# A change to a kernel

A Trainium2 kernel in Tile for eight cores. Each change is traced through the code before it is run; then its result is given, and at the end why.

## The inputs

From the reference program:

~~~python
D_MODEL = 1024
BATCH = 1
SEQ = 1024
DEPTH = 1
ATT_HEADS = 8
ATT_HEAD_DIM = D_MODEL // ATT_HEADS // 2
ATT_V_DIM = 2 * ATT_HEAD_DIM
ATT_WIDTH = ATT_HEADS * ATT_V_DIM
Q_BLOCK = 128
SSM_WIDTH = D_MODEL // 2
SSM_GROUP = 16
SSM_GROUPS = SSM_WIDTH // SSM_GROUP
SSM_STATE = 64
DT_MIN = 1e-3
DT_MAX = 1e-1
N_BRANCHES = 2
SPLIT_SIZES = [ATT_WIDTH] * 4 + [SSM_WIDTH] * 2 + [D_MODEL] * N_BRANCHES
IN_WIDTH = sum(SPLIT_SIZES)
EPS = 1e-5
kernel_name = 'hybrid_diffattn_s5_gated_block'
_first_inputs = setup_float32
_narrow_inputs = setup_float32
~~~

The reference program's inputs, by name, type and shape, before any split over the cores:

~~~text
x: bfloat16 [1, 1024, 1024]
norm_g: bfloat16 [1, 1024]
w_in: bfloat16 [1, 1024, 7168]
lambda_q1: bfloat16 [1, 64]
lambda_k1: bfloat16 [1, 64]
lambda_q2: bfloat16 [1, 64]
lambda_k2: bfloat16 [1, 64]
subln_g: bfloat16 [1, 128]
w_o_att: bfloat16 [1, 1024, 1024]
ssm_lambda_re: bfloat16 [1, 32, 64]
ssm_lambda_im: bfloat16 [1, 32, 64]
ssm_log_dt: bfloat16 [1, 32]
ssm_b_re: bfloat16 [1, 32, 64, 16]
ssm_b_im: bfloat16 [1, 32, 64, 16]
ssm_c_re: bfloat16 [1, 32, 16, 64]
ssm_c_im: bfloat16 [1, 32, 16, 64]
ssm_d: bfloat16 [1, 32, 16]
w_glu: bfloat16 [1, 512, 512]
b_glu: bfloat16 [1, 512]
w_o_ssm: bfloat16 [1, 512, 1024]
w_out: bfloat16 [1, 1024, 1024]
final_g: bfloat16 [1024]
~~~

## The kernel

This version passes the check below. Parts that the changes do not touch are left out, as marked.

~~~python
import functools
import math
import numpy as np
import concourse.bass as bass
from concourse import mybir
from concourse.kernels.custom_comms.operand import DstId, remote_transfer
from concourse.libnrt import PhysicalAddress, get_dma_mask_from_physical, logical_to_physical_core_id
BF = mybir.dt.bfloat16
F32 = mybir.dt.float32
HF = mybir.dt.float16
I32 = mybir.dt.int32
OP = mybir.AluOpType
AF = mybir.ActivationFunctionType
AX = mybir.AxisListType
CORES = [list(range(8))]
P = 128
EPS = 1e-5
RG = ("core_a", "core_b", "hbm")
MAGIC = 12582912.0
# ... lines 20 to 32 left out
def routes(lg, node):
    first = lg - lg % 8
    cores = [logical_to_physical_core_id(first + r, node, trn_type="TRN2") for r in range(8)]
    me = cores[lg % 8]
    allowed = [get_dma_mask_from_physical(me, d) for d in cores]
# ... lines 38 to 43 left out
    for d in cores:
        pa = PhysicalAddress.from_phys(d)
        ids.append(DstId(rid=pa.rid, pnc=pa.pnc))
    return lg % 8, ids, pair, allowed
def scatter(tc, cc, sem, parts):
    for arm in tc.SwitchCoreId([mybir.EngineType.Pool]):
        rank, ids, pair, _ = routes(arm.logical, arm.node_id_4)
        tr = []
        for r in range(8):
            src, dst = parts(rank, r)
            tr.append(remote_transfer(dst_ids=[ids[r]], dma_engine_mask=pair[r], remote_sem=sem.sem, src=src, dst=dst))
        cc.remote_dma_fused(tr)
def kernel(tc, ins, outs):
    nc = tc.nc
    out = outs[0]
    V, S, G, T = nc.vector, nc.scalar, nc.gpsimd, nc.tensor
    D = nc.sync
    pid = nc.partition_id()
    slopes = nc.inline_tensor(
        np.array([[2.0 ** -(h + 1)] for h in range(8)], dtype=np.float32), name="alibi_slopes"
    )
    u_dr = nc.dram_tensor("u_chunks", [P, 512], BF)
    y_dr = nc.dram_tensor("y_rows", [1024, 64], BF)
    from contextlib import ExitStack
    with ExitStack() as es:
        cp = es.enter_context(tc.tile_pool(name="const", bufs=1))
        wk = es.enter_context(tc.tile_pool(name="work", bufs=2))
        wk3 = es.enter_context(tc.tile_pool(name="work3", bufs=3))
        sp = es.enter_context(tc.tile_pool(name="ssm", bufs=1))
        E = mybir.EngineType
# ... lines 74 to 79 stand in the diff
        w_in = ins["w_in"][0].rearrange("(t p) n -> p t n", p=P)
        wqk = cp.tile([P, 8, 256], BF, name="wqk", tag="wqk")
        wvz = cp.tile([P, 8, 256], BF, name="wvz")
        wuz = cp.tile([P, 8, 128], BF, name="wuz")
        wg = cp.tile([P, 8, 256], BF, name="wg")
        off128 = pid * 128
        off64 = pid * 64
        def load_w(dst, base, n=128):
            D.dma_start(out=dst, in_=w_in[:, :, bass.ds((off128 if n == 128 else off64) + base, n)])
        lre = cp.tile([P, 2], BF, name="lre")
        lim = cp.tile([P, 2], BF, name="lim")
        ldt = cp.tile([P, 2], BF, name="ldt")
        g8 = cp.tile([8, P], BF, name="g8")
# ... lines 93 to 99 stand in the diff
        S.dma_start(out=g8[:], in_=ins["norm_g"][0].rearrange("(t p) -> t p", p=P))
        for i in range(4):
            D.dma_start(out=xt[:, i, :], in_=x3[:, i, :])
        load_w(wqk[:, :, 0:128], 0)
        load_w(wqk[:, :, 128:256], 1024)
        for i in range(4, 8):
            D.dma_start(out=xt[:, i, :], in_=x3[:, i, :])
        load_w(wuz[:, :, 0:64], 4096, 64)
        load_w(wuz[:, :, 64:128], 4608, 64)
        load_w(wvz[:, :, 0:128], 2048)
        load_w(wvz[:, :, 128:256], 3072)
        bre = cp.tile([P, 2, 16], BF, name="bre")
        bim = cp.tile([P, 2, 16], BF, name="bim")
        cnat = cp.tile([64, 2, 2, 64], BF, name="cnat")
        dcol = cp.tile([16, 4], BF, name="dcol")
        D.dma_start(out=bre[:], in_=ins["ssm_b_re"][0].rearrange("(q g) p h -> (g p) q h", g=2))
        D.dma_start(out=bim[:], in_=ins["ssm_b_im"][0].rearrange("(q g) p h -> (g p) q h", g=2))
        for ri, nm in enumerate(("ssm_c_re", "ssm_c_im")):
            D.dma_start(out=cnat[:, ri, 0, :], in_=ins[nm][0].rearrange("g h p -> (g h) p"))
        D.dma_start(out=dcol[:], in_=ins["ssm_d"][0].rearrange("g h -> h g"), allow_slow_non_contiguous=True)
        sublb = cp.tile([P, 128], BF, name="sublb")
        D.dma_start(out=sublb[:], in_=ins["subln_g"][0].partition_broadcast(P))
        lamv = cp.tile([P, 4, 64], BF, name="lamv")
        for k, nm in enumerate(("lambda_q1", "lambda_k1", "lambda_q2", "lambda_k2")):
            D.dma_start(out=lamv[:, k, :], in_=ins[nm][0].partition_broadcast(P))
        load_w(wg[:, :, 0:128], 5120)
        load_w(wg[:, :, 128:256], 6144)
        bgl = cp.tile([P, 4], BF, name="bgl")
        D.dma_start(out=bgl[:], in_=ins["b_glu"][0].rearrange("(t p) -> p t", p=P), allow_slow_non_contiguous=True)
        w_o = cp.tile([P, 8, 1024], BF, name="w_o")
        w_glu = cp.tile([P, 4, 512], BF, name="w_glu")
        w_os = cp.tile([P, 4, 1024], BF, name="w_os")
        w_out = cp.tile([P, 8, 1024], BF, name="w_out")
        xres = cp.tile([P, 1024], BF, name="xres")
        fgb = cp.tile([P, 1024], BF, name="fgb")
        def load_late():
            D.dma_start(out=w_glu[:], in_=ins["w_glu"][0].rearrange("(t p) n -> p t n", p=P))
            D.dma_start(out=w_os[:], in_=ins["w_o_ssm"][0].rearrange("(t p) n -> p t n", p=P))
            D.dma_start(out=w_o[:], in_=ins["w_o_att"][0].rearrange("(t p) n -> p t n", p=P))
# ... lines 139 to 146 stand in the diff
        wz = cp.tile([P, 512], BF, name="wz")
# ... lines 148 to 164 stand in the diff
        NA = NE + 128
        cnt = st("cnt", [P, NA])
        G.iota(cnt[:, 0:9], pattern=[[1, 9]], base=0, channel_multiplier=0, allow_small_or_imprecise_dtypes=True)
        G.iota(cnt[:, 9:NE], pattern=[[-1, 8]], base=7, channel_multiplier=0, allow_small_or_imprecise_dtypes=True)
        G.iota(cnt[:, NE:NA], pattern=[[8, 128]], base=0, channel_multiplier=0, allow_small_or_imprecise_dtypes=True)
        G.iota(mast[:], pattern=[[1, 1024]], base=-896, channel_multiplier=-1, allow_small_or_imprecise_dtypes=True)
        G.affine_select(out=mast[:], in_=mast[:], compare_op=OP.is_ge, fill=-1e30, base=896, pattern=[[-1, 1024]], channel_multiplier=1)
        lref, limf, ldtf, dt_ = st("lref", [P, 2]), st("limf", [P, 2]), st("ldtf", [P, 2]), st("dt_", [P, 2])
        dre, th0, rr = st("dre", [P, 2]), st("th0", [P, 2]), st("rr", [P, 2])
        V.tensor_copy(idh[:], idf[:])
        V.tensor_copy(idb[:], idf[:])
        V.tensor_copy(ldtf[:], ldt[:])
        G.tensor_tensor(dt_[:], ebase[:], ldtf[:], OP.pow)
        V.tensor_scalar(lref[:], lre[:], -1e-4, None, OP.min)
        V.tensor_copy(limf[:], lim[:])
        V.tensor_tensor(th0[:], limf[:], dt_[:], OP.mult)
        V.tensor_tensor(dre[:], lref[:], dt_[:], OP.mult)
        V.tensor_scalar(th0[:], th0[:], 1.0 / (2.0 * math.pi), None, OP.mult)
        V.tensor_scalar(rr[:], th0[:], MAGIC, None, OP.add)
        V.tensor_scalar(rr[:], rr[:], -MAGIC, None, OP.add)
        V.tensor_tensor(th0[:], th0[:], rr[:], OP.subtract)
        ang, angr, trg = st("ang", [P, 4, NA]), st("angr", [P, 4, NA]), st("trg", [P, 4, NA])
        for q in range(2):
            for sc in range(2):
                V.tensor_scalar(ang[:, sc * 2 + q, :], cnt[:], th0[:, q:q + 1], 0.25 * sc, OP.mult, OP.add)
        xT = cp.tile([P, 8, 1024], HF, name="xT")
        ms = cp.tile([P, 8], F32, name="ms")
        rstd = cp.tile([P, 8], F32, name="rstd")
        gTf = cp.tile([P, 8], F32, name="gTf")
        tps = {}
        def scale_w(w, ts=range(8)):
            wh = w[:].bitcast(HF)
            for t in ts:
                V.tensor_scalar(wh[:, t, :], w[:, t, :], gTf[:, t:t + 1], None, OP.mult)
            return wh
        def scale_w_act(w):
            wh = w[:].bitcast(HF)
            for t in range(8):
                S.activation(wh[:, t, :], w[:, t, :], AF.Copy, scale=gTf[:, t:t + 1])
            return wh
        def square(i):
            junk = wk3.tile([P, 1024], BF, name="junk", tag="scr")
            S.activation(junk[:], xt[:, i, :], AF.Square, scale=1.0 / 32.0, accum_out=ms[:, i:i + 1])
            G.tensor_scalar(ms[:, i:i + 1], ms[:, i:i + 1], EPS, None, OP.add)
            G.tensor_tensor(rstd[:, i:i + 1], ms[:, i:i + 1], nhalf[:, 0:1], OP.pow)
        def flip(i):
            xn = wk3.tile([P, 1024], HF, name="xn")
            V.tensor_scalar(xn[:], xt[:, i, :], rstd[:, i:i + 1], None, OP.mult)
            tps[i] = ps.tile([P, 8, P], HF, name="tp", tag="ps")
            for t in range(8):
                T.transpose(tps[i][:, t, :], xn[:, t * P:(t + 1) * P], idh[:])
        def flipped(i):
            V.tensor_copy(xT[:, :, i * P:(i + 1) * P], tps.pop(i)[:])
        qz = cp.tile([P, 2, 1024], HF, name="qz")
        kT = cp.tile([P, 1024], HF, name="kT")
        us = cp.tile([64, 8, P], BF, name="us")
        zsT = cp.tile([P, 1024], BF, name="zsT")
        def proj(w, cols, h):
            acc = ps.tile([P, 512], F32, name="acc", tag="ps")
            for t in range(8):
                T.matmul(acc[:], lhsT=w[:, t, cols], rhs=xT[:, t, h * 512:h * 512 + 512], start=t == 0, stop=t == 7)
            return acc
        def q_out(acc, h):
            hs = slice(h * 512, h * 512 + 512)
            S.activation(qz[:, 0, hs], acc[:], AF.Copy, scale=m01[:, 0:1])
            V.tensor_scalar(qz[:, 1, hs], acc[:], m01[:, 1:2], None, OP.mult)
        def k_out(acc, h):
            S.copy(kT[:, h * 512:h * 512 + 512], acc[:])
        def uz_out(pu, h):
            hs = slice(h * 512, h * 512 + 512)
            V.tensor_copy(us[:, :, 64 * h:64 * h + 64], pu[0:64, :].rearrange("p (c j) -> p j c", j=8))
            zt = wk3.tile([P, 512], F32, name="zt", tag="scr")
# ... lines 237 to 298 stand in the diff
            pv = ps.tile([P, 256], F32, name="pv", tag="ps")
            for t in range(8):
                T.matmul(pv[:], lhsT=xT[:, t, i * P:(i + 1) * P], rhs=wvz_h[:, t, :], start=t == 0, stop=t == 7)
            V.tensor_copy(v_sb[:, i, :], pv[:, 0:128])
            th = wk.tile([P, 128], F32, name="th")
            S.activation(th[:], pv[:, 128:256], AF.Tanh, scale=0.5)
# ... lines 305 to 320 stand in the diff
            nk = P * (i + 1)
            a = live[i] = {"pr": []}
            mn = wk3.tile([P, 2], F32, name="mn")
            ls = wk3.tile([P, 2], F32, name="ls")
            for c in range(2):
                s_ps = pb.tile([P, 1024], F32, name="s_ps", tag="pb")
                for k0 in range(0, nk, 512):
                    k1 = min(nk, k0 + 512)
                    T.matmul(s_ps[:, k0:k1], lhsT=qz[:, c, i * P:(i + 1) * P], rhs=kT[:, k0:k1], start=True, stop=True)
                s_sb = wk.tile([P, 1024], F32, name="s_sb")
                V.tensor_tensor_reduce(s_sb[:, 0:nk], s_ps[:, 0:nk], mast[:, 1024 - nk:1024], -1.0, 3.0e38, OP.add, OP.min, mn[:, c:c + 1])
# ... lines 332 to 337 stand in the diff
            V.tensor_scalar(rl[:, 3:4], rl[:, 0:1], 1.0 / math.sqrt(128.0), None, OP.mult)
            a["dg"] = wk3.tile([P, P], BF, name="dg")
            G.tensor_scalar(a["dg"][:], idf[:], rl[:, 2:3], nlam[:, 0:1], OP.mult, OP.mult)
        def probs(i):
            a = live[i]
            a["pT"] = wk.tile([P, 8, P], BF, name="pT")
            for k0 in range(0, i + 1, 4):
                k1 = min(i + 1, k0 + 4)
                pp = ps.tile([P, 4, P], F32, name="pp", tag="ps")
                for kt in range(k0, k1):
                    T.matmul(pp[:, kt - k0, :], lhsT=a["pr"][0][:, kt * P:(kt + 1) * P], rhs=idh[:], start=True, stop=False)
                    T.matmul(pp[:, kt - k0, :], lhsT=a["pr"][1][:, kt * P:(kt + 1) * P], rhs=a["dg"][:], start=False, stop=True)
                if k0 == 0:
                    V.tensor_copy(a["pT"][:, k0:k1, :], pp[:, 0:k1 - k0, :])
                else:
                    S.copy(a["pT"][:, k0:k1, :], pp[:, 0:k1 - k0, :])
        def values(i):
            a = live[i]
            po = ps.tile([P, P], F32, name="po", tag="ps")
            for kt in range(i + 1):
                T.matmul(po[:], lhsT=a["pT"][:, kt, :], rhs=v_sb[:, kt, :], start=kt == 0, stop=kt == i)
            oj = wk.tile([P, P], F32, name="oj")
            oms = wk3.tile([P, 2], F32, name="oms")
            S.activation(oj[:], po[:], AF.Square, scale=a["rl"][:, 3:4], accum_out=oms[:, 0:1])
            G.tensor_scalar(oms[:, 0:1], oms[:, 0:1], EPS, None, OP.add)
# ... lines 363 to 370 stand in the diff
            V.tensor_copy(attT[:, i, :], tp2[:])
        sg = cp.tile([P, 8, 2, P], HF, name="sg")
        def gate(k):
# ... lines 374 to 401 stand in the diff
        G.tensor_tensor(t2[:], lb, i3, OP.mult)
        G.tensor_tensor(t1[:], t1[:], t2[:], OP.add)
        G.tensor_tensor(cr[:], t1[:], den[:], OP.mult)
        G.tensor_tensor(t1[:], lb, l3, OP.mult)
        G.tensor_tensor(t2[:], nre[:], i3, OP.mult)
        G.tensor_tensor(t1[:], t1[:], t2[:], OP.subtract)
        G.tensor_tensor(ci[:], t1[:], den[:], OP.mult)
        bbr, bbi, u1, u2 = (st(n, [P, 2, 16]) for n in ("bbr", "bbi", "u1", "u2"))
        crb, cib = cr[:].to_broadcast([P, 2, 16]), ci[:].to_broadcast([P, 2, 16])
        G.tensor_tensor(u1[:], bre[:], crb, OP.mult)
        G.tensor_tensor(u2[:], bim[:], cib, OP.mult)
        G.tensor_tensor(bbr[:], u1[:], u2[:], OP.subtract)
# ... lines 414 to 424 stand in the diff
            G.tensor_scalar(bb[:, g2:4:2, 1, :], bbi[:], msk[:, g2, 0:1], None, OP.mult)
        for ri in range(2):
            G.tensor_copy(cnat[:, ri, 1, :], cnat[:, ri, 0, :])
        ct = st("ct", [P, 2, 2, 16])
        def c_flip():
            for ri in range(2):
                pc = ps.tile([P, 64], BF, name="pc", tag="ps")
                T.transpose(pc[:], cnat[:, ri, :, :], idb[0:64, 0:64])
# ... lines 433 to 442 stand in the diff
        w1, w2 = st("w1", [P, 2, 9, 16]), st("w2", [P, 2, 9, 16])
        def powers(t, a, n):
            return t[:, :, a:a + n].unsqueeze(3).to_broadcast([P, 2, n, 16])
        def spread(ap, n):
            return ap.unsqueeze(2).to_broadcast([P, 2, n, 16])
        for ri, (a, b, op) in enumerate(((bbr, bbi, OP.subtract), (bbi, bbr, OP.add))):
# ... lines 449 to 454 stand in the diff
            G.tensor_tensor(h2[:], powers(li, 0, 9), spread(ct[:, :, b, :], 9), OP.mult)
# ... lines 456 to 538 stand in the diff
            T.matmul(py[:, g, :], lhsT=ut[:, g, :], rhs=toep[:, g, :], start=True, stop=False)
            for ri, sst in enumerate((ssr, ssi)):
# ... lines 541 to 600 stand in the diff
            for n in range(4):
# ... lines 602 to 618 stand in the diff
            hs = slice(512 * h, 512 * h + 512)
            for t in range(8):
                T.matmul(po2[:, hs], lhsT=mT[:, t, :], rhs=w_out[:, t, hs], start=t == 0, stop=t == 7)
# ... lines 622 to 634 stand in the diff
            rank, ids, _, allowed = routes(arm.logical, arm.node_id_4)
            total = sum(bin(routes(arm.logical - rank + r, arm.node_id_4)[3][0]).count("1") for r in range(8))
            for k in range(NP):
                cc.remote_dma_fused(
                    [remote_transfer(dst_ids=[ids[0]], dma_engine_mask=allowed[0], remote_sem=cc.sems[4 + k].sem, src=ob[rows[k], :], dst=allo[rows[k], rank, :])]
                )
            if rank == 0:
                for k in range(NP):
                    cc.wait_inc(cc.sems[4 + k], total, acquire=[allo[rows[k]]])
        o3 = out[0].rearrange("(r p) d -> p r d", p=P)
        for k in range(NP):
            with tc.If(pid == 0):
                D.dma_start(out=o3[rows[k]], in_=allo[rows[k]])
~~~

## The check

Each version is built for the chip and then run in the instruction-level simulator with its race detector on. The run must end, and the outputs must be finite and agree with the reference within bounds. A version can fail by a data race, a semaphore race, a deadlock, NaN or inf, wrong values, a read of memory that it has not written, or a refusal by the build. The simulator fills memory that was never written with NaN and refuses most reads of bytes that still belong to an earlier tile. Tile gives a tile its slot at its first write; tiles of one tag take their slots in the order in which the code first writes them, while other ready work may be reordered; a deadlock over slots is found when the kernel is built.

## Change 1, to the kernel above

~~~diff
--- before.py
+++ after.py
@@ -74,6 +74,11 @@
         pb = es.enter_context(tc.tile_pool(name="psb", bufs=2, space=bass.MemoryType.PSUM))
         ps = es.enter_context(tc.tile_pool(name="pss", bufs=4, space=bass.MemoryType.PSUM))
         st = lambda nm, shp, dt=F32, tag=None: sp.tile(shp, dt, name=nm, tag=tag or nm)
+        order = tc.manual_schedule(engines={E.PE, E.DVE, E.Activation, E.Pool})
+        order.__enter__()
+        nhalf = cp.tile([P, 8], F32, name="nhalf")
+        V.memset(nhalf[:], -0.5)
+        S.activation(nhalf[:, 4:5], nhalf[:, 0:1], AF.Sin)
         x2 = ins["x"][0]
         xt = cp.tile([P, 8, 1024], BF, name="xt", tag="xa")
         x3 = x2.rearrange("(i p) d -> p i d", p=P)
@@ -93,7 +98,7 @@
         slope = cp.tile([P, 1], F32, name="slope")
         ldt_src = ins["ssm_log_dt"][0].rearrange("(q g) -> g q", g=2)
         for g2 in range(2):
-            S.dma_start(out=ldt[64 * g2:64 * g2 + 64, :], in_=ldt_src[g2].partition_broadcast(64), allow_slow_non_contiguous=True)
+            G.dma_start(out=ldt[64 * g2:64 * g2 + 64, :], in_=ldt_src[g2].partition_broadcast(64), allow_slow_non_contiguous=True)
         S.dma_start(out=lre[:], in_=ins["ssm_lambda_re"][0].rearrange("(q g) p -> (g p) q", g=2), allow_slow_non_contiguous=True)
         S.dma_start(out=lim[:], in_=ins["ssm_lambda_im"][0].rearrange("(q g) p -> (g p) q", g=2), allow_slow_non_contiguous=True)
         S.dma_start(out=slope[:], in_=slopes[bass.ds(pid, 1), :].squeeze(0).partition_broadcast(P))
@@ -139,8 +144,6 @@
             D.dma_start(out=w_out[:], in_=ins["w_out"][0].rearrange("(t p) n -> p t n", p=P))
             D.dma_start(out=xres[:], in_=x2[bass.ds(off128, 128), :])
             D.dma_start(out=fgb[:], in_=ins["final_g"][:].partition_broadcast(P))
-        order = tc.manual_schedule(engines={E.PE, E.DVE, E.Activation, E.Pool})
-        order.__enter__()
         idf = cp.tile([P, P], F32, name="idf")
         idb = cp.tile([P, P], BF, name="idb")
         idh = cp.tile([P, P], HF, name="idh")
@@ -148,17 +151,14 @@
         V.memset(wz[:], 0.0)
         V.memset(idf[:], 1.0)
         G.affine_select(out=idf[:], in_=idf[:], compare_op=OP.is_equal, fill=0.0, base=0, pattern=[[-1, P]], channel_multiplier=1)
-        nhalf = cp.tile([P, 8], F32, name="nhalf")
-        V.memset(nhalf[:], -0.5)
         m01 = cp.tile([P, 2], F32, name="m01")
         V.memset(m01[:], 0.0)
         V.memset(m01[0:64, 0:1], 0.125)
         V.memset(m01[64:128, 1:2], 0.125)
         ebase = cp.tile([P, 2], F32, name="ebase")
         V.memset(ebase[:], math.e)
-        S.activation(nhalf[:, 4:5], nhalf[:, 0:1], AF.Sin)
         warm = ps.tile([P, 512], F32, name="warm", tag="ps")
-        for k in range(14):
+        for k in range(16):
             T.matmul(warm[:], lhsT=wz[:, 0:128], rhs=wz[:], start=True, stop=True)
         mast = cp.tile([P, 1024], F32, name="mast")
         NE = 17
@@ -237,62 +237,6 @@
             S.activation(zt[64:128, :], pu[64:128, :], AF.Tanh, scale=0.5)
             V.scalar_tensor_tensor(zsT[64:128, hs], zt[64:128, :], 1.0, pu[64:128, :], OP.add, OP.mult)
         QC, KC, AC = slice(0, 128), slice(128, 256), slice(0, 128)
-        square(0)
-        square(1)
-        flip(0)
-        V.tensor_scalar(angr[:], ang[:], MAGIC, None, OP.add)
-        flip(1)
-        gps = ps.tile([P, 8], BF, name="gps", tag="ps")
-        T.transpose(gps[:], g8[:], idb[0:8, 0:8])
-        V.tensor_scalar(angr[:], angr[:], -MAGIC, None, OP.add)
-        flipped(0)
-        V.tensor_tensor(ang[:], ang[:], angr[:], OP.subtract)
-        V.tensor_copy(gTf[:], gps[:])
-        square(2)
-        flip(2)
-        flipped(1)
-        square(3)
-        flip(3)
-        flipped(2)
-        wqk_h = scale_w(wqk, range(0, 4))
-        flipped(3)
-        scale_w(wqk, range(4, 8))
-        S.activation(trg[:], ang[:], AF.Sin, scale=2.0 * math.pi * (1.0 - 2e-7))
-        square(4)
-        square(5)
-        pq = proj(wqk_h, QC, 0)
-        flip(4)
-        flip(5)
-        square(6)
-        square(7)
-        q_out(pq, 0)
-        pk = proj(wqk_h, KC, 0)
-        flipped(4)
-        flip(6)
-        flipped(5)
-        flip(7)
-        S.activation(mast[:], mast[:], AF.Copy, scale=slope[:, 0:1])
-        k_out(pk, 0)
-        flipped(6)
-        flipped(7)
-        wuz_h = scale_w(wuz)
-        pq = proj(wqk_h, QC, 1)
-        pk = proj(wqk_h, KC, 1)
-        q_out(pq, 1)
-        k_out(pk, 1)
-        order.__exit__(None, None, None)
-        ljunk = cp.tile([P, 64], F32, name="ljunk")
-        lsum = cp.tile([P, 2], F32, name="lsum")
-        for k in range(2):
-            V.tensor_tensor_reduce(ljunk[:], lamv[:, 2 * k, :], lamv[:, 2 * k + 1, :], 1.0, 0.0, OP.mult, OP.add, lsum[:, k:k + 1])
-        lexp = cp.tile([P, 2], F32, name="lexp")
-        S.activation(lexp[:], lsum[:], AF.Exp)
-        lam_init = 0.8 - 0.6 * math.exp(-0.3 * 0)
-        nlam = cp.tile([P, 1], F32, name="nlam")
-        V.tensor_tensor(nlam[:], lexp[:, 1:2], lexp[:, 0:1], OP.subtract)
-        V.tensor_scalar(nlam[:], nlam[:], -lam_init, None, OP.add)
-        subl = cp.tile([P, 128], F32, name="subl")
-        V.tensor_scalar(subl[:], sublb[:], 0.5 * (1.0 - lam_init), None, OP.mult)
         v_sb = cp.tile([P, 8, P], BF, name="v_sb")
         zg = cp.tile([P, 8, P], BF, name="zg")
         def vz_tile(i):
@@ -305,16 +249,6 @@
             zz = wk.tile([P, 128], F32, name="zz")
             V.scalar_tensor_tensor(zz[:], th[:], 1.0, pv[:, 128:256], OP.add, OP.mult)
             G.tensor_tensor(zg[:, i, :], zz[:], subl[:], OP.mult)
-        load_late()
-        y_r = cp.tile([P, 8, 64], BF, name="y_r")
-        zs_r = cp.tile([P, 4, P], BF, name="zs_r")
-        sg_r = cp.tile([P, 8, 2, P], HF, name="sg_r")
-        att_r = cp.tile([P, 8, P], BF, name="att_r")
-        allo = cp.tile([P, 8, 1024], BF, name="allo", tag="xa")
-        cc = es.enter_context(
-            tc.collective(replica_groups=CORES, shared_outs=[y_r[:], zs_r[:], sg_r[:], att_r[:], allo[:]], sems=8)
-        )
-        s0, s1, s2, s3 = cc.sems[0:4]
         attT = cp.tile([P, 8, P], BF, name="attT")
         live = {}
         def scores(i):
@@ -332,6 +266,10 @@
                 pr = wk.tile([P, 1024], HF, name=f"pr{c}")
                 S.activation(pr[:, 0:nk], s_sb[:, 0:nk], AF.Exp, bias=mn[:, c:c + 1], scale=-1.0, accum_out=ls[:, c:c + 1])
                 a["pr"].append(pr)
+            a["ls"] = ls
+        def norms(i):
+            a = live[i]
+            ls = a["ls"]
             rl = a["rl"] = wk3.tile([P, 4], F32, name="rl")
             V.reciprocal(rl[:, 0:2], ls[:])
             V.tensor_tensor(rl[:, 2:3], ls[:, 0:1], rl[:, 1:2], OP.mult)
@@ -363,8 +301,11 @@
             G.tensor_tensor(oms[:, 1:2], oms[:, 0:1], nhalf[:, 0:1], OP.pow)
             ors = wk3.tile([P, 1], F32, name="ors")
             G.tensor_tensor(ors[:], oms[:, 1:2], a["rl"][:, 0:1], OP.mult)
+            a["ors"], a["po"] = ors, po
+        def gated(i):
+            a = live[i]
             a["at"] = wk.tile([P, P], BF, name="at")
-            V.scalar_tensor_tensor(a["at"][:], po[:], ors[:], zg[:, i, :], OP.mult, OP.mult)
+            V.scalar_tensor_tensor(a["at"][:], a["po"][:], a["ors"][:], zg[:, i, :], OP.mult, OP.mult)
         def turned(i):
             tp2 = ps.tile([P, P], BF, name="tp2", tag="ps")
             T.transpose(tp2[:], live.pop(i)["at"][:], idb[:])
@@ -374,28 +315,64 @@
             gi, h = divmod(k, 2)
             pg = proj(wg_h, slice(gi * P, gi * P + P), h)
             S.activation(sg[:, 4 * h:4 * h + 4, gi, :], pg[:].rearrange("p (s q) -> p s q", q=P), AF.Tanh, scale=0.5)
-        order = tc.manual_schedule(engines={E.PE})
-        order.__enter__()
-        scores(3)
-        for h in range(2):
-            uz_out(proj(wuz_h, AC, h), h)
-        ut = st("ut", [P, 4, P], BF)
-        u_jhgc = u_dr[:, :].rearrange("(j h) (g c) -> g h j c", h=16, c=P)
-        for g in range(4):
-            D.dma_start(out=u_jhgc[g], in_=us[16 * g:16 * g + 16, :, :])
-        D.dma_start(out=ut[:].rearrange("p g c -> p (g c)"), in_=u_dr[:, :])
-        wvz_h = scale_w_act(wvz)
-        ex, lr, li = st("ex", [P, 2, NE]), st("lr", [P, 2, NE]), st("li", [P, 2, NE])
-        for q in range(2):
-            S.activation(ex[:, q, :], cnt[:, 0:NE], AF.Exp, scale=dre[:, q:q + 1])
-        G.tensor_tensor(lr[:], ex[:], trg[:, 2:4, 0:NE], OP.mult)
-        G.tensor_tensor(li[:], ex[:], trg[:, 0:2, 0:NE], OP.mult)
+        load_late()
+        msk = st("msk", [P, 2, 2])
+        G.memset(msk[:], 0.0)
+        for g2 in range(2):
+            G.memset(msk[64 * g2:64 * g2 + 64, g2, 0:1], 1.0)
+            G.memset(msk[64 * g2:64 * g2 + 64, g2, 1:2], -1.0)
+        toep = st("toep", [P, 4, P], BF)
+        G.memset(toep[:], 0.0)
         den, t1, t2, nre, cr, ci = (st(n, [P, 2, 1]) for n in ("den", "t1", "t2", "nre", "cr", "ci"))
         l3, i3 = lref[:].unsqueeze(2), limf[:].unsqueeze(2)
         G.tensor_tensor(t1[:], l3, l3, OP.mult)
         G.tensor_tensor(t2[:], i3, i3, OP.mult)
         G.tensor_tensor(den[:], t1[:], t2[:], OP.add)
         V.reciprocal(den[:], den[:])
+        hb = st("hb", [P, 4])
+        square(0)
+        square(1)
+        flip(0)
+        V.tensor_scalar(angr[:], ang[:], MAGIC, None, OP.add)
+        flip(1)
+        gps = ps.tile([P, 8], BF, name="gps", tag="ps")
+        T.transpose(gps[:], g8[:], idb[0:8, 0:8])
+        V.tensor_scalar(angr[:], angr[:], -MAGIC, None, OP.add)
+        flipped(0)
+        V.tensor_tensor(ang[:], ang[:], angr[:], OP.subtract)
+        V.tensor_copy(gTf[:], gps[:])
+        square(2)
+        flip(2)
+        flipped(1)
+        square(3)
+        flip(3)
+        flipped(2)
+        wqk_h = scale_w(wqk, range(0, 4))
+        flipped(3)
+        scale_w(wqk, range(4, 8))
+        S.activation(trg[:], ang[:], AF.Sin, scale=2.0 * math.pi * (1.0 - 2e-7))
+        S.activation(mast[:], mast[:], AF.Copy, scale=slope[:, 0:1])
+        square(4)
+        square(5)
+        pq = proj(wqk_h, QC, 0)
+        flip(4)
+        square(6)
+        flip(5)
+        square(7)
+        q_out(pq, 0)
+        pk = proj(wqk_h, KC, 0)
+        flipped(4)
+        flip(6)
+        flipped(5)
+        flip(7)
+        k_out(pk, 0)
+        flipped(6)
+        flipped(7)
+        ex, lr, li = st("ex", [P, 2, NE]), st("lr", [P, 2, NE]), st("li", [P, 2, NE])
+        for q in range(2):
+            S.activation(ex[:, q, :], cnt[:, 0:NE], AF.Exp, scale=dre[:, q:q + 1])
+        G.tensor_tensor(lr[:], ex[:], trg[:, 2:4, 0:NE], OP.mult)
+        G.tensor_tensor(li[:], ex[:], trg[:, 0:2, 0:NE], OP.mult)
         G.tensor_scalar(nre[:], lr[:, :, 1:2], -1.0, None, OP.add)
         lb = li[:, :, 1:2]
         G.tensor_tensor(t1[:], nre[:], l3, OP.mult)
@@ -414,11 +391,6 @@
         G.tensor_tensor(u1[:], bim[:], crb, OP.mult)
         G.tensor_tensor(u2[:], bre[:], cib, OP.mult)
         G.tensor_tensor(bbi[:], u1[:], u2[:], OP.add)
-        msk = st("msk", [P, 2, 2])
-        G.memset(msk[:], 0.0)
-        for g2 in range(2):
-            G.memset(msk[64 * g2:64 * g2 + 64, g2, 0:1], 1.0)
-            G.memset(msk[64 * g2:64 * g2 + 64, g2, 1:2], -1.0)
         bb = st("bb", [P, 4, 2, 16], BF)
         for g2 in range(2):
             G.tensor_scalar(bb[:, g2:4:2, 0, :], bbr[:], msk[:, g2, 0:1], None, OP.mult)
@@ -433,10 +405,14 @@
                 pc4 = pc[:].rearrange("p (q g h) -> p q g h", q=2, g=2)
                 for g2 in range(2):
                     V.tensor_copy(ct[64 * g2:64 * g2 + 64, :, ri, :], pc4[64 * g2:64 * g2 + 64, :, g2, :])
+        wuz_h = scale_w(wuz)
+        pq = proj(wqk_h, QC, 1)
+        scores(3)
+        q_out(pq, 1)
+        pk = proj(wqk_h, KC, 1)
         c_flip()
-        for i in range(4):
-            vz_tile(i)
-        wg_h = scale_w_act(wg)
+        k_out(pk, 1)
+        wvz_h = scale_w_act(wvz)
         winT = st("winT", [P, 2, 2, P], BF)
         hwt = st("hwt", [P, 4, 2, 9, 16], BF)
         win = st("win", [P, 2, 2, 8, 16], BF)
@@ -449,6 +425,37 @@
             G.tensor_tensor(w1[:, :, 0:8], powers(lr, 9, 8), spread(a[:], 8), OP.mult)
             G.tensor_tensor(w2[:, :, 0:8], powers(li, 9, 8), spread(b[:], 8), OP.mult)
             G.tensor_tensor(win[:, :, ri], w1[:, :, 0:8], w2[:, :, 0:8], op)
+        ljunk = cp.tile([P, 64], F32, name="ljunk")
+        lsum = cp.tile([P, 2], F32, name="lsum")
+        for k in range(2):
+            V.tensor_tensor_reduce(ljunk[:], lamv[:, 2 * k, :], lamv[:, 2 * k + 1, :], 1.0, 0.0, OP.mult, OP.add, lsum[:, k:k + 1])
+        lexp = cp.tile([P, 2], F32, name="lexp")
+        S.activation(lexp[:], lsum[:], AF.Exp)
+        lam_init = 0.8 - 0.6 * math.exp(-0.3 * 0)
+        nlam = cp.tile([P, 1], F32, name="nlam")
+        V.tensor_tensor(nlam[:], lexp[:, 1:2], lexp[:, 0:1], OP.subtract)
+        V.tensor_scalar(nlam[:], nlam[:], -lam_init, None, OP.add)
+        subl = cp.tile([P, 128], F32, name="subl")
+        V.tensor_scalar(subl[:], sublb[:], 0.5 * (1.0 - lam_init), None, OP.mult)
+        y_r = cp.tile([P, 8, 64], BF, name="y_r")
+        zs_r = cp.tile([P, 4, P], BF, name="zs_r")
+        sg_r = cp.tile([P, 8, 2, P], HF, name="sg_r")
+        att_r = cp.tile([P, 8, P], BF, name="att_r")
+        allo = cp.tile([P, 8, 1024], BF, name="allo", tag="xa")
+        cc = es.enter_context(
+            tc.collective(replica_groups=CORES, shared_outs=[y_r[:], zs_r[:], sg_r[:], att_r[:], allo[:]], sems=8)
+        )
+        s0, s1, s2, s3 = cc.sems[0:4]
+        uz_out(proj(wuz_h, AC, 0), 0)
+        norms(3)
+        scores(2)
+        uz_out(proj(wuz_h, AC, 1), 1)
+        ut = st("ut", [P, 4, P], BF)
+        u_jhgc = u_dr[:, :].rearrange("(j h) (g c) -> g h j c", h=16, c=P)
+        for g in range(4):
+            D.dma_start(out=u_jhgc[g], in_=us[16 * g:16 * g + 16, :, :])
+        D.dma_start(out=ut[:].rearrange("p g c -> p (g c)"), in_=u_dr[:, :])
+        vz_tile(0)
         for ri, (a, b, op) in enumerate(((0, 1, OP.subtract), (1, 0, OP.add))):
             h1, h2 = st(f"h1{ri}", [P, 2, 9, 16], tag=("zr", "yr")[ri]), st(f"h2{ri}", [P, 2, 9, 16], tag=("zi", "yi")[ri])
             G.tensor_tensor(h1[:], powers(lr, 0, 9), spread(ct[:, :, a, :], 9), OP.mult)
@@ -456,83 +463,99 @@
             G.tensor_tensor(h1[:], h1[:], h2[:], op)
             for g2 in range(2):
                 S.activation(hwt[:, g2:4:2, ri].rearrange("p g n h -> p g (n h)"), h1[:].rearrange("p q n h -> p q (n h)"), AF.Copy, scale=msk[:, g2, ri:ri + 1])
+        dd = st("dd", [16, 4, 16])
+        G.tensor_tensor(dd[:], idf[0:16, 0:16].unsqueeze(1).to_broadcast([16, 4, 16]), dcol[:].unsqueeze(2).to_broadcast([16, 4, 16]), OP.mult)
+        vz_tile(1)
+        G.tensor_scalar(hb[:], bgl[:], 0.5, None, OP.mult)
+        vz_tile(2)
+        norms(2)
+        scores(7)
+        wg_h = scale_w_act(wg)
         probs(3)
-        scores(2)
+        vz_tile(3)
         vz_tile(4)
         values(3)
-        probs(2)
-        scores(7)
-        vz_tile(5)
-        turned(3)
-        values(2)
-        vz_tile(6)
-        scatter(tc, cc, s0, lambda me, r: (zsT[64:128, r * P:(r + 1) * P], zs_r[64 * (me % 2):64 * (me % 2) + 64, me // 2, :]))
-        cc.wait_inc(s0, 16, acquire=[zs_r[:]], expected_ns=3000)
         pw = ps.tile([P, 4, P], BF, name="pw", tag="ps")
         for q in range(2):
             for ri in range(2):
                 T.transpose(pw[:, q * 2 + ri, :], win[:, q, ri].rearrange("p j h -> p (j h)"), idb[:])
         V.tensor_copy(winT[:].rearrange("p q r m -> p (q r) m"), pw[:])
+        norms(7)
+        scores(6)
+        gated(3)
+        probs(2)
+        turned(3)
+        vz_tile(5)
         pk2 = ps.tile([16, 4, P], F32, name="pk2", tag="ps")
         for g in range(4):
             for ri in range(2):
                 T.matmul(pk2[:, g, :], lhsT=bb[:, g, ri, :], rhs=hwt[:, g, ri, 0:8, :].rearrange("p n h -> p (n h)"), start=ri == 0, stop=ri == 1)
         gk = st("gk", [16, 4, P], BF)
         V.tensor_copy(gk[:], pk2[:])
-        dd = st("dd", [16, 4, 16])
-        G.tensor_tensor(dd[:], idf[0:16, 0:16].unsqueeze(1).to_broadcast([16, 4, 16]), dcol[:].unsqueeze(2).to_broadcast([16, 4, 16]), OP.mult)
         V.tensor_tensor(gk[:, :, 0:16], pk2[:, :, 0:16], dd[:], OP.add)
-        toep = st("toep", [P, 4, P], BF)
-        G.memset(toep[:], 0.0)
         for j in range(8):
             nc.sync.dma_start(out=toep[16 * j:16 * j + 16, :, 16 * j:P], in_=gk[:, :, 0:P - 16 * j])
+        values(2)
+        probs(7)
+        vz_tile(6)
         vz_tile(7)
-        turned(2)
-        probs(7)
-        scores(6)
-        gate(0)
         values(7)
+        norms(6)
+        scores(5)
+        gated(2)
+        gated(7)
         px = ps.tile([P, 2, 2, P], F32, name="px", tag="ps")
         for g in range(4):
             q, g2 = divmod(g, 2)
             for ri in range(2):
                 T.matmul(px[64 * g2:64 * g2 + 64, ri, q, :], lhsT=winT[:, q, ri, 64 * g2:64 * g2 + 64], rhs=ut[:, g, :], start=True, stop=True)
         xs = st("xs", [P, 2, 2, P])
-        V.tensor_copy(xs[:], px[:])
+        S.copy(xs[:], px[:])
         sn, cs = trg[:, 0:2, NE:NA], trg[:, 2:4, NE:NA]
         a1, a2 = st("a1", [P, 2, P]), st("a2", [P, 2, P])
         zr, zi = st("zr", [P, 2, P]), st("zi", [P, 2, P])
-        V.tensor_tensor(a1[:], xs[:, 0], cs, OP.mult)
+        G.tensor_tensor(a1[:], xs[:, 0], cs, OP.mult)
         G.tensor_tensor(a2[:], xs[:, 1], sn, OP.mult)
-        V.tensor_tensor(zr[:], a1[:], a2[:], OP.add)
+        G.tensor_tensor(zr[:], a1[:], a2[:], OP.add)
         b1, b2 = st("b1", [P, 2, P]), st("b2", [P, 2, P])
-        V.tensor_tensor(b1[:], xs[:, 1], cs, OP.mult)
+        G.tensor_tensor(b1[:], xs[:, 1], cs, OP.mult)
         G.tensor_tensor(b2[:], xs[:, 0], sn, OP.mult)
-        V.tensor_tensor(zi[:], b1[:], b2[:], OP.subtract)
+        G.tensor_tensor(zi[:], b1[:], b2[:], OP.subtract)
+        probs(6)
+        turned(2)
+        turned(7)
+        gate(0)
+        values(6)
         yr, yi = st("yr", [P, 2, P]), st("yi", [P, 2, P])
         for q in range(2):
             rho = ex[:, q, 8:9].to_broadcast([P, P])
             V.tensor_tensor_scan(yr[:, q, :], rho, zr[:, q, :], 0.0, OP.mult, OP.add)
             V.tensor_tensor_scan(yi[:, q, :], rho, zi[:, q, :], 0.0, OP.mult, OP.add)
+        norms(5)
+        scores(4)
+        gated(6)
+        probs(5)
+        turned(6)
+        gate(1)
+        values(5)
         ssr = st("ssr", [P, 2, P], BF)
         ssi = st("ssi", [P, 2, P], BF)
-        V.memset(ssr[:, :, 0:1], 0.0)
-        V.memset(ssi[:, :, 0:1], 0.0)
+        G.memset(ssr[:, :, 0:1], 0.0)
+        G.memset(ssi[:, :, 0:1], 0.0)
         M = P - 1
-        V.tensor_tensor(a1[:], yr[:], cs, OP.mult)
+        G.tensor_tensor(a1[:], yr[:], cs, OP.mult)
         G.tensor_tensor(a2[:], yi[:], sn, OP.mult)
-        V.tensor_tensor(ssr[:, :, 1:P], a1[:, :, 0:M], a2[:, :, 0:M], OP.subtract)
-        V.tensor_tensor(b1[:], yi[:], cs, OP.mult)
+        G.tensor_tensor(ssr[:, :, 1:P], a1[:, :, 0:M], a2[:, :, 0:M], OP.subtract)
+        G.tensor_tensor(b1[:], yi[:], cs, OP.mult)
         G.tensor_tensor(b2[:], yr[:], sn, OP.mult)
-        V.tensor_tensor(ssi[:, :, 1:P], b1[:, :, 0:M], b2[:, :, 0:M], OP.add)
-        probs(6)
-        scores(5)
-        gate(1)
-        turned(7)
-        values(6)
-        probs(5)
-        scores(4)
+        G.tensor_tensor(ssi[:, :, 1:P], b1[:, :, 0:M], b2[:, :, 0:M], OP.add)
+        norms(4)
+        scores(1)
+        gated(5)
+        probs(4)
+        turned(5)
         gate(2)
+        values(4)
         py = ps.tile([P, 4, P], F32, name="py", tag="ps")
         for g in range(4):
             q = g // 2
@@ -541,60 +564,54 @@
                 T.matmul(py[:, g, :], lhsT=sst[:, q, :], rhs=hwt[:, g, ri, 1:9, :].rearrange("p n h -> p (n h)"), start=False, stop=ri == 1)
         yv, y2, y3, ygl = st("yv", [P, 512], tag="xs"), st("y2", [P, 512]), st("y3", [P, 512]), st("ygl", [P, 8, 4, 16], BF)
         pyf = py[:].rearrange("p g m -> p (g m)")
-        V.tensor_copy(yv[:], pyf)
-        V.tensor_tensor(y2[:], yv[:], yv[:], OP.mult)
-        V.tensor_scalar(y2[:], y2[:], 0.044715, 1.0, OP.mult, OP.add)
-        V.tensor_tensor(y3[:], y2[:], yv[:], OP.mult)
+        S.copy(yv[:], pyf)
+        S.activation(y2[:], pyf, AF.Square)
+        G.tensor_scalar(y2[:], y2[:], 0.044715, 1.0, OP.mult, OP.add)
+        G.tensor_tensor(y3[:], y2[:], yv[:], OP.mult)
+        norms(1)
+        scores(0)
+        gated(4)
+        probs(1)
+        turned(4)
+        gate(3)
         S.activation(y2[:], y3[:], AF.Tanh, scale=math.sqrt(2.0 / math.pi))
-        V.tensor_scalar(y2[:], y2[:], 0.5, 0.5, OP.mult, OP.add)
-        V.tensor_tensor(
-            ygl[:].rearrange("p i g h -> p g i h"),
-            y2[:].rearrange("p (g i h) -> p g i h", g=4, i=8),
-            yv[:].rearrange("p (g i h) -> p g i h", g=4, i=8),
-            OP.mult,
-        )
-        turned(6)
-        values(5)
-        probs(4)
-        scores(1)
-        gate(3)
+        for g in range(4):
+            gs = slice(g * P, g * P + P)
+            V.scalar_tensor_tensor(ygl[:, :, g, :], y2[:, gs].rearrange("p (i h) -> p i h", i=8), 1.0, yv[:, gs].rearrange("p (i h) -> p i h", i=8), OP.add, OP.mult)
+        D.dma_start(out=y_dr[:, :].rearrange("(c i) f -> c (i f)", i=8), in_=ygl[:].rearrange("c i g h -> c (i g h)"))
+        scatter(tc, cc, s0, lambda me, r: (zsT[64:128, r * P:(r + 1) * P], zs_r[64 * (me % 2):64 * (me % 2) + 64, me // 2, :]))
+        cc.wait_inc(s0, 16, acquire=[zs_r[:]], expected_ns=3000)
+        values(1)
+        norms(0)
+        probs(0)
+        gated(1)
+        turned(1)
+        scatter(tc, cc, s2, lambda me, r: (y_dr[r * P:(r + 1) * P, :], y_r[:, me, :]))
+        cc.wait_inc(s2, 16, acquire=[y_r[:]], expected_ns=3000)
+        values(0)
+        gated(0)
+        turned(0)
         scatter(tc, cc, s1, lambda me, r: (sg[:, r].rearrange("p g q -> p (g q)"), sg_r[:, me].rearrange("p g q -> p (g q)")))
         cc.wait_inc(s1, 16, acquire=[sg_r[:]], expected_ns=3000)
-        D.dma_start(out=y_dr[:, :].rearrange("(c i) f -> c (i f)", i=8), in_=ygl[:].rearrange("c i g h -> c (i g h)"))
-        scatter(tc, cc, s2, lambda me, r: (y_dr[r * P:(r + 1) * P, :], y_r[:, me, :]))
-        cc.wait_inc(s2, 16, acquire=[y_r[:]], expected_ns=3000)
-        turned(5)
-        values(4)
-        probs(1)
-        scores(0)
-        values(1)
-        turned(4)
-        probs(0)
-        turned(1)
-        values(0)
+        scatter(tc, cc, s3, lambda me, r: (attT[:, r, :], att_r[:, me, :]))
+        cc.wait_inc(s3, 16, acquire=[att_r[:]], expected_ns=3000)
+        yT = st("yT", [P, 4, P], BF, tag="a1")
+        gth = st("gth", [P, 4, P], tag="y2")
+        yz = st("yz", [P, 4, P], tag="y3")
+        ysT = st("ysT", [P, 4, P], BF, tag="b1")
         yf = y_r[:].rearrange("p r f -> p (r f)")
         pyt = ps.tile([P, 4, P], BF, name="pyt", tag="ps")
         for t in range(4):
             T.transpose(pyt[:, t, :], yf[:, t * P:(t + 1) * P], idb[:])
-        yT = st("yT", [P, 4, P], BF, tag="a1")
-        V.tensor_copy(yT[:], pyt[:])
-        hb = st("hb", [P, 4])
-        G.tensor_scalar(hb[:], bgl[:], 0.5, None, OP.mult)
+        V.tensor_scalar(yT[:], pyt[:], 0.5, None, OP.mult)
         pgl = ps.tile([P, 4, P], F32, name="pgl", tag="ps")
-        gth = st("gth", [P, 4, P], tag="y2")
         for n in range(4):
             for t in range(4):
                 T.matmul(pgl[:, n, :], lhsT=w_glu[:, t, n * P:(n + 1) * P], rhs=yT[:, t, :], start=t == 0, stop=t == 3)
         for n in range(4):
             S.activation(gth[:, n, :], pgl[:, n, :], AF.Tanh, scale=0.5, bias=hb[:, n:n + 1])
-        G.tensor_scalar(gth[:], gth[:], 0.25, 0.25, OP.mult, OP.add)
-        yz = st("yz", [P, 4, P], tag="y3")
-        G.tensor_tensor(yz[:], yT[:], zs_r[:], OP.mult)
-        ysT = st("ysT", [P, 4, P], BF, tag="b1")
-        V.tensor_tensor(ysT[:], gth[:], yz[:], OP.mult)
-        turned(0)
-        scatter(tc, cc, s3, lambda me, r: (attT[:, r, :], att_r[:, me, :]))
-        cc.wait_inc(s3, 16, acquire=[att_r[:]], expected_ns=3000)
+        V.scalar_tensor_tensor(yz[:], yT[:], 0.25, zs_r[:], OP.mult, OP.mult)
+        V.scalar_tensor_tensor(ysT[:], gth[:], 1.0, yz[:], OP.add, OP.mult)
         mss = cp.tile([P, 8, P], F32, name="mss", tag="wqk")
         for h in range(2):
             pm = ps.tile([P, 4, P], F32, name="pm", tag="ps")
@@ -602,17 +619,17 @@
                 for t in range(4):
                     T.matmul(pm[:, n, :], lhsT=w_os[:, t, (4 * h + n) * P:(4 * h + n + 1) * P], rhs=ysT[:, t, :], start=t == 0, stop=t == 3)
             V.scalar_tensor_tensor(mss[:, 4 * h:4 * h + 4, :], sg_r[:, 4 * h:4 * h + 4, 1, :], 1.0, pm[:], OP.add, OP.mult)
-        order.__exit__(None, None, None)
         mT = cp.tile([P, 8, P], BF, name="mT")
-        for h in range(2):
-            pa = ps.tile([P, 4, P], F32, name="pa", tag="ps")
-            for n in range(4):
+        for h in range(4):
+            pa = ps.tile([P, 2, P], F32, name="pa", tag="ps")
+            for n in range(2):
                 for t in range(8):
-                    T.matmul(pa[:, n, :], lhsT=w_o[:, t, (4 * h + n) * P:(4 * h + n + 1) * P], rhs=att_r[:, t, :], start=t == 0, stop=t == 7)
-            ma = wk3.tile([P, 4, P], F32, name="ma", tag="scr")
-            V.scalar_tensor_tensor(ma[:], sg_r[:, 4 * h:4 * h + 4, 0, :], 1.0, pa[:], OP.add, OP.mult)
-            V.tensor_tensor(mT[:, 4 * h:4 * h + 4, :], ma[:], mss[:, 4 * h:4 * h + 4, :], OP.add)
+                    T.matmul(pa[:, n, :], lhsT=w_o[:, t, (2 * h + n) * P:(2 * h + n + 1) * P], rhs=att_r[:, t, :], start=t == 0, stop=t == 7)
+            ma = wk3.tile([P, 2, P], F32, name="ma", tag="scr")
+            V.scalar_tensor_tensor(ma[:], sg_r[:, 2 * h:2 * h + 2, 0, :], 1.0, pa[:], OP.add, OP.mult)
+            V.tensor_tensor(mT[:, 2 * h:2 * h + 2, :], ma[:], mss[:, 2 * h:2 * h + 2, :], OP.add)
         xo = wk.tile([P, 1024], F32, name="xo", tag="s_sb")
+        xg = wk.tile([P, 1024], F32, name="xg", tag="s_sb")
         fss = cp.tile([P, 2], F32, name="fss")
         po2 = pb.tile([P, 1024], F32, name="po2", tag="pb")
         for h in range(2):
@@ -622,13 +639,15 @@
             V.scalar_tensor_tensor(xo[:, hs], po2[:, hs], 0.5, xres[:, hs], OP.mult, OP.add)
             fj = wk3.tile([P, 512], F32, name="fj", tag="scr")
             S.activation(fj[:], xo[:, hs], AF.Square, scale=1.0 / 32.0, accum_out=fss[:, h:h + 1])
+            V.tensor_tensor(xg[:, hs], xo[:, hs], fgb[:, hs], OP.mult)
         fms = cp.tile([P, 1], F32, name="fms")
-        G.tensor_tensor(fms[:], fss[:, 0:1], fss[:, 1:2], OP.add)
-        G.tensor_scalar(fms[:], fms[:], EPS, None, OP.add)
+        V.scalar_tensor_tensor(fms[:], fss[:, 0:1], EPS, fss[:, 1:2], OP.add, OP.add)
         frs = cp.tile([P, 1], F32, name="frs")
         G.tensor_tensor(frs[:], fms[:], nhalf[:, 0:1], OP.pow)
         ob = cp.tile([P, 1024], BF, name="ob")
-        V.scalar_tensor_tensor(ob[:], xo[:], frs[:], fgb[:], OP.mult, OP.mult)
+        V.tensor_scalar(ob[:, 0:512], xg[:, 0:512], frs[:], None, OP.mult)
+        S.activation(ob[:, 512:1024], xg[:, 512:1024], AF.Copy, scale=frs[:])
+        order.__exit__(None, None, None)
         NP = 4
         rows = [slice(k * P // NP, (k + 1) * P // NP) for k in range(NP)]
         for arm in tc.SwitchCoreId([mybir.EngineType.Pool]):
~~~

### Trace

1. The hunks in order.
- `order` opens before the first loads; `nhalf`, its memset and the `Sin` move up.
- `ldt` loads go from `S` to `G`.
- The old `order` opening and old `nhalf` go; warm matmuls 14 to 16.
- The front block (`square`, `flip`, `proj`) and lambda block move down; the first `order.__exit__` goes.
- `scores` is split into `scores` and `norms`, `values` into `values` and `gated` (tags `rl`, `dg`, `ors`, `at`, and `po` in `ps`).
- `msk`, `toep`, `den`, `hb` move up; `ex`, `lr`, `li` follow the projections; the collective moves down.
- The head order is rewritten (tags `pr0`, `pr1`, `pT`, `s_sb`, `ps`, `pb`).
- State-space work moves from `V` to `G` and `S`; GELU and GLU constants are refactored; scatters are reordered.
- `pa` shrinks to two blocks; `xg` takes tag `s_sb`; `ob` is split over `V` and `S`; `order` closes after `ob`.

2. Are moved names defined before use? `vz_tile` reads `subl` and `wvz_h`; both are assigned before `vz_tile(0)`. `norms(3)` reads `nlam`, written in the lambda block above it. `gate(0)` follows `wg_h`. `den` reads `lref` and `limf`, which stand above. `toep` is memset before the eight DMAs from `gk`. `hb` is written by `G.tensor_scalar(hb[:], bgl[:], ...)` before `gth`. Every name has its writer.

3. Are data ready for each head? `scores(3)` takes `qz` columns 384..511 and `kT` 0..511, written by `q_out(pq, 0)` and `k_out(pk, 0)` above it. `mast` is scaled earlier on `S`. `scores(7)` needs the second halves, written by `q_out(pq, 1)` and `k_out(pk, 1)`. `values(3)` reads `v_sb` 0..3 after `vz_tile(4)`; `values(7)` follows `vz_tile(7)`. Each `gated(i)` follows `vz_tile(i)`.

4. Early `ps` slots (four of one bank). `tp0`, `tp1`, `gps` are three; `flipped(0)` frees one before `flip(2)`. Then `pq`, `tp4`, `tp5`, and `pk` make four; `flipped(4)` precedes `flip(6)` and `flipped(5)` precedes `flip(7)`. `q_out(pq, 0)` waits on nothing later. Around `c_flip`, `pk` and two `pc` are live after `q_out(pq, 1)`. Four slots suffice.

5. Does `pr0`, with two slots, deadlock? First writes run 3, 2, 7, 6, 5, 4, 1, 0. `scores(7)` comes before `probs(3)`, so the third `pr0` must wait for head 3's slot, whose last reader is `probs(3)` on PE. The list names engines, `engines={E.PE, E.DVE, E.Activation, E.Pool}`, so an order per engine is followed.
- PE: the `scores(7)` matmuls need `pb` slots, freed by the reduces of head 2, which are earlier on `V`. Next on PE is `probs(3)`.
- `probs(3)` needs `pr(3)`, `dg(3)` from `norms(3)`, and a `pp` bank. The prior tiles `pv` 0..2 have readers on `V` and `S` that stand before `scores(7)`.
- `S`: `exp(7,0)` waits, then proceeds once `probs(3)` is done. Nothing that `probs(3)` needs stands behind that exp on `S`; its only copy, with `k0 == 0`, is on `V`.
No cycle forms between the engines.

6. The same question for `scores(6)` before `probs(2)`: `exp(6,0)` needs head 2's slot. PE passes `scores(6)` once head 7's reduces free `pb`. Reduce 6 needs `s_sb` from exp 7, already released by `probs(3)`. `probs(2)` then needs one bank, with only `po(3)` held. `gated(3)` on `V` waits on `ors(3)`, whose `G` work and `Square` precede exp 6. From head 5 on, `probs` of the slot's holder precedes: `scores(5)` after `probs(7)`, `scores(4)` after `probs(6)`, `scores(0)` after `probs(4)`. These also unwind.

7. Does `po`, held longer, exhaust `ps`? The worst stretch is `values(2)`, `probs(7)` (two `pp`), `vz_tile(6)`, `vz_tile(7)`, `values(7)`. `po2` stays until `gated(2)`; each `pp` and `pv` has readers that stand before `scores(5)`. At `values(7)` the held banks are `po2` and `po7`, and `px` is the third. Later only one `po` is held, as with `po4` beside `py`. `at` has two slots: 2 and 7 are live, and both `turned` come before `gated(6)`.

8. The other rotating tiles. With three slots, `rl(6)` needs `rl(3)`, last read by the `ors` product of `values(3)`; `dg(6)` needs `probs(3)`; `ls(6)` needs `norms(3)`. With two, `pT(7)` needs `values(3)`. Each reader is earlier on its engine.

9. Work moved to `G`: does any operand lie in PSUM? The Trainium skill on PSUM bars GpSimd from it. `px` goes through `S.copy(xs[:], px[:])`; `py` through `S.copy(yv[:], pyf)` and `S.activation(y2[:], pyf, AF.Square)`. All new `G` compute inputs (`xs`, `cs`, `a1`, `a2`, `b1`, `b2`, `yr`, `yi`, `y2`, `yv`) are SBUF. The skill's VectorE limit of one PSUM tensor also holds: `gated` has `po` alone, `yz` none.

10. Shared `ssm` tags. `h1` and `h2` occupy `zr`, `zi`, `yr`, `yi`; their `S` readers come before the `zr` write. `yv` on tag `xs` first writes after four `G` reads. `yT` on `a1` and `ysT` on `b1` come after the `ssr`, `ssi` products. `xo` and `xg` take both `s_sb` slots after all heads. No tile is overwritten early.

11. Arithmetic. `ygl` is `(tanh+1)*yv`, twice the GELU, and `yT` multiplies by 0.5. `gth` was `0.25*(t+1)`; now `yz` carries 0.25 and `ysT` multiplies by `gth+1`. `fms` is `fss0 + EPS + fss1`. `ob` is `xo*fgb*frs`, covering columns 0..511 and 512..1023. `pa` covers blocks 0..7 as 2h+n, with `sg_r` slices to match. The values agree.

12. Scatters. Each has its own semaphore among `s0..s3` and the same count 16. The order s0, s2, s1, s3 is the same on every core, so each sends before it waits. `attT` and `sg` are complete before their scatters; `y_dr` is stored before s2. `allo` shares `xa` with `xt`, whose last reader, `flip(7)`, stands before the collective. How the builder treats a collective and core arms inside a Pool order is not shown in these lines.

13. Weighing: no certain fault appears. The riskiest new access is the `pr0` write of `scores(7)` into head 3's slot, closed by `probs(3)`, which PE reaches without needing that exp. The forecast is a pass, with the remaining risk a slot deadlock at build.

Verdict before the run: it passes the check (chance of passing: 72 in 100).

### Result

The version passed the check.

## Why change 1 passed

A near version deadlocked:

~~~text
concourse.bass_interp.DeadlockException: Deadlock detected!
Tile allo_259 (needed by I-261, InstRemoteDMABroadcastHostgenTriggerAnt from kernel.py::257) is waiting for a slot of tag 'xa' of pool 'const' (bufs=1); all of that tag's slots are held by xt_124.
If the tiles on a line above must be live at the same time, raise bufs= for their tag or give some of them another tag.
Core 0, ins I-262, InstRegisterAlu from kernel.py::257 deadlocked waiting for instruction I-261, InstRemoteDMABroadcastHostgenTriggerAnt from kernel.py::257 to start in instruction I-262
[cut]
~~~

From that version to this one:

~~~diff
--- before.py
+++ after.py
@@ -250,13 +250,4 @@
             V.scalar_tensor_tensor(zz[:], th[:], 1.0, pv[:, 128:256], OP.add, OP.mult)
             G.tensor_tensor(zg[:, i, :], zz[:], subl[:], OP.mult)
-        y_r = cp.tile([P, 8, 64], BF, name="y_r")
-        zs_r = cp.tile([P, 4, P], BF, name="zs_r")
-        sg_r = cp.tile([P, 8, 2, P], HF, name="sg_r")
-        att_r = cp.tile([P, 8, P], BF, name="att_r")
-        allo = cp.tile([P, 8, 1024], BF, name="allo", tag="xa")
-        cc = es.enter_context(
-            tc.collective(replica_groups=CORES, shared_outs=[y_r[:], zs_r[:], sg_r[:], att_r[:], allo[:]], sems=8)
-        )
-        s0, s1, s2, s3 = cc.sems[0:4]
         attT = cp.tile([P, 8, P], BF, name="attT")
         live = {}
@@ -447,4 +438,13 @@
         subl = cp.tile([P, 128], F32, name="subl")
         V.tensor_scalar(subl[:], sublb[:], 0.5 * (1.0 - lam_init), None, OP.mult)
+        y_r = cp.tile([P, 8, 64], BF, name="y_r")
+        zs_r = cp.tile([P, 4, P], BF, name="zs_r")
+        sg_r = cp.tile([P, 8, 2, P], HF, name="sg_r")
+        att_r = cp.tile([P, 8, P], BF, name="att_r")
+        allo = cp.tile([P, 8, 1024], BF, name="allo", tag="xa")
+        cc = es.enter_context(
+            tc.collective(replica_groups=CORES, shared_outs=[y_r[:], zs_r[:], sg_r[:], att_r[:], allo[:]], sems=8)
+        )
+        s0, s1, s2, s3 = cc.sems[0:4]
         uz_out(proj(wuz_h, AC, 0), 0)
         norms(3)
~~~

The easiest place to break was the opening of the collective, whose shared output `allo` takes tag `xa` in pool `const` (`bufs=1`), the slot `xt` holds. Tile gives `allo` the slot only after the last reads of `xt`.

In the near version `tc.collective(...)` stood before `attT`, ahead of `square(0)`, and Pool was already under `tc.manual_schedule`. The message says I-261, a remote-DMA trigger that needs `allo_259`, waits for the `xa` slot held by `xt_124`, and I-262 waits for I-261. Likely both sit on Pool. The reads that free `xt` are in `square` and `flip`; `flip` scales by `rstd`, written by `G.tensor_tensor(rstd[:, i:i + 1], ...)` on Pool, behind the trigger in code order. So Pool waits for `xt`, and `xt` waits for Pool. The message prints the slot and its holder; the Pool half of the cycle comes from the code.

This version declares `allo` and opens the collective after `V.tensor_scalar(subl[:], ...)`. `square(7)` and `flip(7)`, with all their Pool work, already stand above it, so the slot frees without anything behind the trigger. In the kernel before the change the collective also followed all `xt` reads, after the first `order.__exit__`.

On a chip. No chip run of this version is shown, and a pass in the simulator leaves that open.

The trace in hindsight. Step 12 decided it: `flip(7)`, the last reader of `xt`, "stands before the collective". It did not say why this matters under the Pool order: `rstd` is Pool work that must precede the trigger. Step 13 ranked `pr0` instead.

Step 10 is false in "their S readers" for `h2`: only `h1` is read by `S.activation`; `h2` is read by `G.tensor_tensor(h1[:], h1[:], h2[:], op)`, also ahead of the `zr` write.

Step 1's "`ex`, `lr`, `li` follow the projections" holds only for the first halves of q and k: `proj(wqk_h, QC, 1)` and `proj(wqk_h, KC, 1)` stand below them.

Step 12's "each sends before it waits" leans on `cc.wait_inc` as a wait; by default it executes nothing, and later accesses to the `acquire=` buffers wait.

The pass settles the slot doubts of steps 4 to 8 for this order, and step 12's doubt about a collective inside a Pool order.

To carry over. When a manual order over Pool is widened past a collective, check each shared output's tag: if another tile holds its only slot, the Pool work that the reads which free it depend on must stand above the opening of the collective, unless the tag gets more `bufs` or the output another tag.
